# A change to a kernel

A Trainium2 kernel in raw Bass. Each change is traced through the code before it is run; then its result is given, and at the end why.

## The inputs

From the reference program:

~~~python
D_MODEL = 1024
BATCH = 1
SEQ = 512
DEPTH = 2
N_MEM = 256
EPS = 1e-6
HEAD_DIM = 128
RET_HEADS = D_MODEL // (2 * HEAD_DIM)
RET_DK = HEAD_DIM
RET_DV = HEAD_DIM
RET_CHUNK = 128
ROPE_BASE = 10000.0
HG_HEADS = D_MODEL // (2 * HEAD_DIM)
HG_DK = HEAD_DIM
HG_DV = HEAD_DIM
HG_CHUNK = 64
F_FLOOR = 1e-6
DSA_HEADS = D_MODEL // HEAD_DIM
DSA_HD = HEAD_DIM
DSA_BRANCHES = ((128, 1), (512, 4), (2048, 16))
DSA_BLOCK = 128
REL_BUCKETS = 32
REL_MAX_DIST = 2048
XA_HEADS = 4
XA_HD = D_MODEL // XA_HEADS
D_FF = ((8 * D_MODEL // 3 + 127) // 128) * 128
CONV_W = 3
N_EVEN = (DEPTH + 1) // 2
N_ODD = DEPTH // 2
EV_SIZES = (RET_HEADS * RET_DK, RET_HEADS * RET_DK, RET_HEADS * RET_DV, RET_HEADS * RET_DV,
            HG_HEADS * HG_DK, HG_HEADS * HG_DK, HG_HEADS * HG_DV, HG_HEADS * HG_DV)
EV_IN = sum(EV_SIZES)
EV_OUT = RET_HEADS * RET_DV + HG_HEADS * HG_DV
OD_IN = 3 * DSA_HEADS * DSA_HD
OD_OUT = DSA_HEADS * DSA_HD
HEAD_DIM_2 = 64
D_ATTN = D_MODEL // 2
def setup_inputs(seed=0):
    out = dict(first_inputs(seed))
    for name, value in second_inputs(seed + 1).items():
        if name != "x":
            out[name + "_2"] = value
    return out
def setup_inputs(seed=0):
    import zlib
    import numpy as np
    out = dict(_drawn_inputs(seed))
    spreads = {}
    factors = {'ev_ret_norm_g': 3.48,
     'ev_hg_norm_g': 3.3,
     'od_q_norm_g': 8.0,
     'od_k_norm_g': 8.0,
     'xa_norm_g': 8.0,
     'xa_mem_norm_g': 6.813,
     'xa_q_norm_g': 8.0,
     'xa_k_norm_g': 8.0,
     'ffn_conv_b': 4.454,
     'q_norm_g_2': 21.444,
     'k_norm_g_2': 8.0,
     'norm_ffn_g_2': 3.242,
     'pool_scale_2': 3.101}
    for name, (base, spread) in spreads.items():
        noise = np.random.default_rng([zlib.crc32(name.encode()), seed]).standard_normal(out[name].shape)
        drawn = base * np.exp(spread * noise) if base else spread * noise
        out[name] = jnp.asarray(drawn.astype(out[name].dtype))
    for name, factor in factors.items():
        out[name] = (out[name] * factor).astype(out[name].dtype)
    return out
~~~

## The kernel

This version passes the check below. Parts that the changes do not touch are left out, as marked.

~~~python
import contextlib
import math
import numpy as np
import concourse.bass as bass
from concourse import mybir
F32 = mybir.dt.float32
F32R = mybir.dt.float32r
I32 = mybir.dt.int32
ALU = mybir.AluOpType
ACT = mybir.ActivationFunctionType
AX = mybir.AxisListType
P = 128
S = 512
M = 256
D = 1024
KT = D // P
ST = S // P
# ... lines 18 to 32 left out
for _name, _n in (("mix", KT), ("q", 1), ("k", 1), ("cw", 6), ("ps", KT), ("ffn", KT)):
    P2[_name] = (sum(n for _, n in P2.values()), _n)
P2_N = sum(n for _, n in P2.values())
UNITS_1 = (70, 66)
UNITS_2 = 64
N_UNITS = sum(UNITS_1) + 2 * UNITS_2
# ... lines 39 to 44 stand in the diff
def tables():
    t = np.arange(S, dtype=np.float32)
    half = P // 2
    inv = (1.0 / (np.float32(10000.0) ** (np.arange(half, dtype=np.float32) / half))).astype(np.float32)
    ang = (t[None, :] * inv[:, None]).astype(np.float32).astype(np.float64)
    cos, sin = np.cos(ang), np.sin(ang)
# ... lines 51 to 83 left out
        self.base, self.off = 0, 0
# ... lines 85 to 90 left out
def wait(eng, sem, v):
    if not isinstance(v, int) or v > 0:
        eng.wait_ge(sem, v)
class Counts:
    def __init__(self, eng, chain_sem=None):
        self.eng, self.sem = eng, chain_sem
        self.job = Pos()
# ... lines 98 to 102 left out
        self.bc = Pos()
        self.nrm = Pos()
        self.row = Pos()
        self.lay = Pos()
# ... lines 107 to 113 left out
    def link(self, ins):
        ins.then_inc(self.sem, 1)
        self.chain.off += 1
        self.eng.wait_ge(self.sem, self.chain.v)
    @contextlib.contextmanager
    def repeat(self, n, **per):
        before = {k: (pos.base, pos.off) for k, pos in self.all.items()}
# ... lines 121 to 125 left out
        for k, (base, off) in before.items():
# ... lines 127 to 130 left out
def program(nc, a, out, scratch):
    ctx = contextlib.ExitStack()
    with ctx:
        WS_T = 44
        base = (nc.sbuf_base + 31) // 32 * 32
        ws = ctx.enter_context(nc.sbuf_tensor("ws", [P, WS_T, S], F32))
        assert nc.sbuf_base - base == WS_T * S * 4
        wsr = nc.alloc_sbuf_tensor_at("wsr", [P, WS_T, S], F32R, offset=base)
        def sb(name, shape, dt=F32):
            return ctx.enter_context(nc.sbuf_tensor(name, shape, dt))
        def sem(name):
            return ctx.enter_context(nc.semaphore(name))
# ... lines 143 to 160 left out
        fbc = sb("fbc", [8, 1])
# ... lines 162 to 165 left out
        rsb = sb("rsb", [P, 32])
        gqk = sb("gqk", [P, 6])
# ... lines 168 to 171 left out
        tick = sb("tick", [P, 1])
        G = ctx.enter_context(nc.psum_tensor("G", [P, 4, S], F32))
        psS = ctx.enter_context(nc.psum_tensor("psS", [P, 2, S], F32))
        psT = ctx.enter_context(nc.psum_tensor("psT", [P, 2, S], F32))
# ... lines 176 to 180 left out
        MEMT, MH, ML, KX, MV, XQ, XP, XPT = 0, 4, 8, 12, 16, 20, 28, 32
        OQ, OK, OV, OE, OP, OPT = 0, 8, 16, 24, 32, 36
        FQ, FK, FV, FP, CDEC, FNC, FPT, CX, CB, CC, PX_, PINV, PL = 0, 4, 8, 12, 42, 16, 24, 32, 34, 36, 38, 40, 42
        MG, GATE = 8, 16
# ... lines 185 to 193 left out
        xpt = flat(XPT, 4).rearrange("p (h k q) -> p h k q", h=2, k=2)
        ov = flat(OV, 8).rearrange("p (t c) -> p t c", c=D)
        opt = flat(OPT, 8).rearrange("p (h k q) -> p h k q", h=2, k=4)
        fpt = flat(FPT, 8).rearrange("p (h k q) -> p h k q", h=2, k=4)
# ... lines 198 to 203 left out
        raw_in = [sem("raw_in0"), sem("raw_in1")]
        wh_ready, wl_ready = sem("wh_ready"), sem("wl_ready")
        job_done, job_free, piece_done = sem("job_done"), sem("job_free"), sem("piece_done")
        act_read = sem("act_read")
        sq_ready, sq_used = sem("sq_ready"), sem("sq_used")
        ms_ready, rs_ready = sem("ms_ready"), sem("rs_ready")
        diag_ready, rb_ready = sem("diag_ready"), sem("rb_ready")
        tn_ready, nh_ready, nl_ready = sem("tn_ready"), sem("nh_ready"), sem("nl_ready")
        s_done, mx_ready, p_exp, p_ready = sem("s_done"), sem("mx_ready"), sem("p_exp"), sem("p_ready")
        t_done, pt_ready = sem("t_done"), sem("pt_ready")
        x_in, par_in, table_in = sem("x_in"), sem("par_in"), sem("table_in")
# ... lines 215 to 221 stand in the diff
        f_done, f_act, c_ready = sem("f_done"), sem("f_act"), sem("c_ready")
        ln_in, ln_ready = sem("ln_in"), sem("ln_ready")
        he_in, he_exp, hz_ready, hs_done, hm_ready = (sem("he_in"), sem("he_exp"), sem("hz_ready"),
                                                      sem("hs_done"), sem("hm_ready"))
        b33_in, b33_mask = sem("b33_in"), sem("b33_mask")
        bias_sub, bias_exp, bias_sum, bias_ln, bias_row, bias_out = (
            sem("bias_sub"), sem("bias_exp"), sem("bias_sum"), sem("bias_ln"),
            sem("bias_row"), sem("bias_out"))
        lb_sub, lb_exp = sem("lb_sub"), sem("lb_exp")
        act_y, act_g, ffn_h, ffn_ready = sem("act_y"), sem("act_g"), sem("ffn_h"), sem("ffn_ready")
        pd_ready, pdh_ready, pdl_ready = sem("pd_ready"), sem("pdh_ready"), sem("pdl_ready")
        cv_ready, cvh_ready, cvl_ready = sem("cv_ready"), sem("cvh_ready"), sem("cvl_ready")
        mg_ready, mgh_ready, mgl_ready = sem("mg_ready"), sem("mgh_ready"), sem("mgl_ready")
# ... lines 235 to 244 left out
        LAYER = dict(job=JOBS_2, unit=UNITS_2, sq=12, stat=4, bc=10, row=32, nrm=16, hd=FT // 2, piece=8,
                     lay=1, ar=14, mg=8, mh=4)
        block = ctx.enter_context(nc.Block())
        @block.sync
        def _(sp):
            sp.dma_start(x[:], a["x"]).then_inc(x_in, 16)
            for dst, s_ in ((par1[:], a["par1"]), (parx[:], a["parx"]), (par2[:], a["par2"]), (fb[:], a["fb"]),
                            (causal[:], a["causal"]), (hmask[:], a["hg_masks"])):
                sp.dma_start(dst, s_).then_inc(par_in, 16)
            for j in range(2):
                sp.dma_start(raw[:, j, :], a["units"][j]).then_inc(raw_in[j], 16)
            with sp.Fori(1, (N_UNITS + 2) // 2) as i:
                for j in range(2):
                    sp.wait_ge(wl_ready, i * 2 + (j - 1))
                    sp.dma_start(raw[:, j, :], a["units"][i * 2 + j]).then_inc(raw_in[j], 16)
            sp.wait_ge(job_free, JOBS_ALL + 2)
# ... lines 261 to 263 left out
        def _(pe):
# ... lines 265 to 267 left out
            def take_job():
                pe.wait_ge(job_free, c.job.v + 1)
            def end_job(mm):
                mm.then_inc(job_done, 1)
                c.job.off += 1
            def passes(o, w0, w1, op, k, cols, first, last, swap=False):
                u = c.unit.p
                for n, (w, h) in enumerate(((wH, op[0]), (wH, op[1]), (wL, op[0]))):
                    wt, mv = w[:, u, w0:w1], h[:, k, cols]
                    mm = pe.matmul(o, mv if swap else wt, wt if swap else mv,
                                   start=first and n == 0, stop=last and n == 2)
                return mm
# ... lines 280 to 329 left out
            def spread(w=S, lo=0, hi=P, bank=None):
                pe.wait_ge(diag_ready, c.bc.v + 1)
                pe.matmul(psT[lo:hi, c.bc.p if bank is None else bank, 0:w], ones[:, lo:hi],
                          diag[:, c.bc.p, 0:w], start=True, stop=True).then_inc(rb_ready, 1)
                c.bc.off += 1
            def residual(op, pieces=None, mem=False, operand=None, own_spread=True):
                for jj in range(4):
# ... lines 337 to 352 left out
                    if mem and jj == 1:
                        spread(w=M)
                    if jj:
                        stats("all", jj - 1)
                stats("all", 3)
                if own_spread:
                    spread()
# ... lines 360 to 387 stand in the diff
            pd_op = (wsr[:, PX_:PX_ + 2, :], wsr[:, PL:PL + 2, :])
            cv_op = (wsr[:, CC:CC + 2, :], wsr[:, CB:CB + 2, :])
            at_op = (wsr[:, FQ:FQ + 4, :], wsr[:, FK:FK + 4, :])
            def ffn():
                plain(h_op, operand=normed)
                plain(h_op)
# ... lines 394 to 416 left out
            for l in range(2):
                spread()
                if l == 0:
# ... lines 420 to 427 left out
                    pe.wait_ge(job_free, c.job.v + 2)
                    for s_ in range(18):
                        if s_ < 16:
                            h, jb = s_ // 4, s_ % 4
                            wait(pe, rp_ready, s_ - 1)
# ... lines 433 to 444 left out
                    pe.wait_ge(job_free, c.job.v + 2)
# ... lines 446 to 495 left out
                    residual(h_op, mem=True, operand=normed)
                    c.nrm.off += 8
                else:
                    for j in range(12):
                        if j < 8:
                            plain(h_op, operand=normed if j == 0 else None)
                        else:
# ... lines 503 to 519 stand in the diff
                    residual(h_op, mem=True)
                pe.wait_ge(nl_ready, c.nrm.v + 8)
                c.nrm.off += 8
                for j in range(8):
                    if j < 4:
                        plain(m_op, w=M)
# ... lines 526 to 533 left out
                        stats("pair", j - 1)
                c.nrm.off += 8
                stats("pair", 3)
                def score(r):
                    h, qt = r // ST, r % ST
                    for t in range(2):
# ... lines 540 to 551 stand in the diff
                residual(h_op)
                ffn()
            with c.repeat(2, **LAYER):
                spread()
                for j in range(10):
                    if j in (4, 5):
                        token_major(h_op)
                    else:
# ... lines 560 to 569 stand in the diff
                    if h % 2 == 0:
                        take_job()
                    mm = pe.matmul(G[:, c.job.p * 2 + h % 2, :], ident[0:8, h:h + 1].to_broadcast([8, P]),
# ... lines 573 to 592 stand in the diff
                for jj in range(4):
                    take_job()
                    for t in range(2):
                        o = 2 * jj + t
                        mm = passes(G[:, c.job.p * 2 + t, :], (KT + o) * P, (KT + o + 1) * P, pd_op, o // 4,
                                    slice(0, S), True, True)
                    end_job(mm)
# ... lines 600 to 602 left out
                pe.wait_ge(cvl_ready, c.lay.v - 3)
# ... lines 604 to 623 left out
        def _(act):
# ... lines 625 to 633 left out
            def step(read=None, unit=True):
                act.wait_ge(job_done, c.job.v + 1)
                g = G[:, c.job.p * 2:c.job.p * 2 + 2, :]
                if read:
                    read(g)
                c.job.off += 1
                if unit:
                    split(job_done, c.job.v)
# ... lines 642 to 645 left out
            def store(dst, func):
                def read(g):
                    activation(dst, g, func).then_inc(act_read, 1)
                    c.ar.off += 1
                return read
# ... lines 651 to 656 left out
            def residual(pieces=False, mem=None):
# ... lines 658 to 662 left out
                for jj in range(4):
# ... lines 664 to 669 left out
                    act.wait_ge(job_free, c.job.v + 2)
# ... lines 671 to 674 left out
            def attention(rows, nk, probs, exp, copy, out_h, per_job):
                n_out = 0
                def out():
                    nonlocal n_out
                    step(store(out_h(n_out), ACT.Copy), unit=False)
                    n_out += 1
                for s_ in range(rows + LAG):
                    if s_ < rows:
                        act.wait_ge(mx_ready, c.row.v + (s_ + 1))
                        exp(s_).then_inc(p_exp, 1)
                    r = s_ - LAG
# ... lines 686 to 693 stand in the diff
                c.lay.off += 1
            def exp_plain(r, p_):
                return activation(p_, p_, ACT.Exp, bias=mxt[:, r % 4:r % 4 + 1], accum_out=den[:, r % 4:r % 4 + 1])
            def copy_rows(pt, n):
                def copy(r):
                    h, qt = r // ST, r % ST
# ... lines 700 to 703 left out
            def ffn(l):
                def pair_step(i):
                    act.wait_ge(job_done, c.job.v + 1)
                    g = G[:, c.job.p * 2:c.job.p * 2 + 2, :]
                    if l is not None:
                        for t in range(2):
                            ins = activation(sq[:, 0, t, :], g[:, t, :], ACT.Identity,
                                             bias=col1(l, "cb", i * 2 + t) if isinstance(i, int) else
                                             par1[:, l, bass.ds(i * 2 + (P1["cb"][0] + t), 1)],
                                             scale=par1[:, l, bass.ds(i * 2 + (P1["cw"][0] + 2 * FT + t), 1)])
                        ins.then_inc(act_y, 1)
                        act.wait_ge(job_free, c.job.v + 3)
# ... lines 716 to 720 left out
                    act.wait_ge(job_free, c.job.v + 3)
# ... lines 722 to 749 left out
            for l in range(2):
                if l == 0:
# ... lines 752 to 781 left out
                    for m in range(2):
                        c.job.off += 1
                        act.wait_ge(job_free, c.job.v + 2)
# ... lines 785 to 815 left out
            with c.repeat(2, chain=2, **LAYER):
                heads(h_tiles)
                act.dma_start(ws[:, PINV:PINV + 2, :], a["pool_inv"].rearrange("p (a b) -> p a b", b=S))\
                    .then_inc(pinv_in, 16)
                for j in range(10):
                    step(square if j < 4 else None)
# ... lines 822 to 828 stand in the diff
                    step(unit=False)
                probs = lambda r: ws[:, FP + r % 4, 0:(r % ST + 1) * P]
                attention(32, None, probs, lambda r: exp_plain(r, probs(r)),
                          copy_rows(fpt, lambda r: r % ST + 1), lambda m: wsr[:, FQ + 2 * m:FQ + 2 * m + 2, :], 4)
                act.wait_ge(pd_ready, c.lay.v - 3)
# ... lines 834 to 837 left out
                def gates(second):
                    for jj in range(4):
                        def read(g):
                            if second:
                                act.wait_ge(job_free, c.job.v - 1)
# ... lines 843 to 846 left out
                act.wait_ge(cv_ready, c.lay.v - 3)
# ... lines 848 to 862 left out
        def _(dve):
# ... lines 864 to 871 left out
            def step(read=None, unit=True, act_too=False):
                dve.wait_ge(job_done, c.job.v + 1)
                if act_too:
                    dve.wait_ge(act_read, c.ar.v + 1)
                    c.ar.off += 1
                g = G[:, c.job.p * 2:c.job.p * 2 + 2, :]
                if read:
                    read(g)
                else:
                    dve.wait_ge(job_free, c.job.v + 2)
                    V.memset(tick[:], 0.0).then_inc(job_free, 1)
                c.job.off += 1
                if unit:
                    split()
            def store(dst, form=lambda g: g, mul=None):
                def read(g):
                    if mul is None:
                        V.tensor_copy(dst, form(g)).then_inc(job_free, 1)
                    else:
                        V.tensor_scalar(dst, form(g), mul, None, ALU.mult).then_inc(job_free, 1)
                return read
            quarters = lambda g: g.rearrange("p a (b c) -> p (a b) c", c=256)
            def squared(m, read):
                def both(g):
                    dve.wait_ge(sq_ready, c.sq.v + (m + 1))
                    read(g)
                return both
            def rstd(pairs, cols, count):
                c.sq.off += pairs
                dve.wait_ge(sq_used, c.sq.v)
                V.tensor_scalar(ms[:, 0:cols], st[:, 0:cols], 1.0 / count, EPS, ALU.mult, ALU.add).then_inc(ms_ready, 1)
                c.stat.off += 1
                dve.wait_ge(rs_ready, c.stat.v)
            def diagonal(cols):
                wait(dve, rb_ready, c.bc.v - 1)
                for tt, col in enumerate(cols):
                    ins = V.tensor_scalar(diag[:, c.bc.p, tt * P:tt * P + P], ident[:], rsb[:, col:col + 1], None, ALU.mult)
                ins.then_inc(diag_ready, 1)
                c.bc.off += 1
            def norm(src, gain, w=S):
                dve.wait_ge(rb_ready, c.bc.v)
                bank = (c.bc.off - 1) % 2
# ... lines 914 to 922 left out
            def residual(pieces=False, mem=None):
                for jj in range(4):
# ... lines 925 to 927 left out
                    def add(g):
                        V.tensor_tensor(x[:, 2 * jj:2 * jj + 2, :], x[:, 2 * jj:2 * jj + 2, :], g, ALU.add)\
                            .then_inc(job_free, 1)
# ... lines 931 to 936 left out
            def attention(rows, probs, row, out_h, out_l, per_job):
                n_out = 0
                def out():
                    nonlocal n_out
                    def tail(g):
                        V.tensor_tensor(out_l(n_out), g, out_h(n_out).bitcast(F32), ALU.subtract).then_inc(job_free, 1)
                    step(tail, unit=False, act_too=True)
                    n_out += 1
                for s_ in range(rows + 2):
                    if s_ < rows:
                        dve.wait_ge(s_done, c.row.v + (s_ + 1))
                        row(s_)
                    r = s_ - 1
                    if 0 <= r < rows:
# ... lines 951 to 958 stand in the diff
                c.lay.off += 1
            def row_max(r, src):
                return V.tensor_reduce(mxt[:, r % 4:r % 4 + 1], src, AX.X, ALU.max, negate=True)
            def ffn(l):
                def pair_step(i):
                    dve.wait_ge(job_done, c.job.v + 1)
                    g = G[:, c.job.p * 2:c.job.p * 2 + 2, :]
                    if l is not None:
                        dve.wait_ge(act_y, c.hd.v + 1)
                        for tap, lag in ((1, 1), (0, 2)):
                            for t in range(2):
                                w = par1[:, l, bass.ds(i * 2 + (P1["cw"][0] + tap * FT + t), 1)]
                                ins = V.scalar_tensor_tensor(sq[:, 0, t, lag:S], g[:, t, 0:S - lag], w,
# ... lines 972 to 974 left out
                        ins.then_inc(job_free, 1)
                    else:
                        dve.wait_ge(act_g, c.hd.v + 1)
                        dve.wait_ge(job_free, c.job.v + 2)
                        V.memset(tick[:], 0.0).then_inc(job_free, 1)
# ... lines 980 to 985 left out
                    V.tensor_tensor(sq[:, 1], sq[:, 0], g, ALU.mult).then_inc(job_free, 1)
# ... lines 987 to 993 left out
            dve.sem_inc(job_free, 2)
# ... lines 995 to 1000 left out
            def bias_rows():
                def whole(g):
                    V.tensor_copy(bb[:, 0:2, 0:S], g[0:8]).then_inc(job_free, 1)
                def rest(g):
                    V.tensor_copy(bb[:, 2, 0:S], g[0:8, 0, :])
                    V.tensor_copy(bb[:, :, S:E_W], g[0:8, 1, 0:3 * P].rearrange("p (b w) -> p b w", b=3))\
                        .then_inc(job_free, 1)
                step(whole, unit=False)
                step(rest, unit=False)
                dve.wait_ge(job_free, c.job.v + 2)
# ... lines 1011 to 1025 left out
            def bias_sums():
                dve.wait_ge(bias_exp, 1)
                c.link(V.tensor_tensor(bs, bb[:, 0, :], bb[:, 1, :], ALU.add))
                V.tensor_tensor(bs, bs, bb[:, 2, :], ALU.add).then_inc(bias_sum, 1)
# ... lines 1030 to 1036 left out
                V.tensor_tensor(bs, bs, bm, ALU.add).then_inc(bias_row, 1)
# ... lines 1038 to 1043 left out
            for l in range(2):
                if l == 0:
                    dve.wait_ge(table_in, 32)
                    dve.wait_ge(nl_ready, c.nrm.v)
                    def rotary(dst):
                        def read(g):
# ... lines 1050 to 1052 left out
                            ins = V.tensor_tensor(tn[p1], g[p0], rot_s[p0].unsqueeze(1).to_broadcast([64, 2, S]), ALU.mult)
# ... lines 1054 to 1057 left out
                    def forget(jj):
                        def read(g):
                            f2, k2 = ws[:, CUM + 2 * jj:CUM + 2 * jj + 2, :], ws[:, KEY + 2 * jj:KEY + 2 * jj + 2, :]
                            for t in range(2):
                                h = 2 * jj + t
                                ins = V.tensor_scalar(f2[:, t, :], f2[:, t, :], oml[:, h:h + 1], lb[:, h:h + 1],
# ... lines 1064 to 1090 left out
                    V.memset(tick[:], 0.0).then_inc(ln_in, 1)
                    n_out = 0
                    for s_ in range(17):
                        if s_ < 16:
                            h, jb = s_ // 4, s_ % 4
                            w = S - jb * P
                            dve.wait_ge(rs_done, s_ + 1)
# ... lines 1098 to 1102 left out
                    for h in range(4):
                        dve.wait_ge(mean_done, h + 1)
                        V.scalar_tensor_tensor(ws[:, XC + h, :], psS[:, h % 2, :], -1.0 / P, ws[:, OS + h, :],
                                               ALU.mult, ALU.add).then_inc(xc_ready, 1)
                    def head_norm(src, gain, gate):
                        rstd(2, 16, P)
                        first = c.bc.off
                        diagonal(range(4))
                        for h in range(4):
                            if h < 3:
                                diagonal(range(4 * h + 4, 4 * h + 8))
                            dve.wait_ge(rb_ready, c.bc.v - (1 if h < 3 else 0))
# ... lines 1115 to 1128 left out
                    def mask(lev):
                        for h in range(4):
# ... lines 1131 to 1134 left out
                            if lev == 0:
                                ins = V.tensor_tensor(d, b, hmask[:, 0:1, :].to_broadcast([P, 4, P]), ALU.mult)
                            elif lev < 6:
                                ins = V.copy_predicated(d, hmask[:, lev:lev + 1, :].bitcast(I32).to_broadcast([P, 4, P]), b)
                            elif lev == 6:
                                ins = V.tensor_copy(hsx1[:, h], b[:, 0:2, :])
                            else:
                                ins = V.tensor_copy(ws[:, SX2 + h, :], psS[:, n % 2, :])
                            ins.then_inc(hm_ready, 1)
                    for lev in range(8):
# ... lines 1145 to 1150 left out
                        if lev == 0:
                            v = cum.rearrange("p (n l) -> p n l", l=4)
                            ins = V.tensor_tensor(flat(ZB, 4).rearrange("p (n l) -> p n l", l=4), v,
                                                  v[:, :, 0:1].to_broadcast([P, 512, 4]), ALU.subtract)
                        else:
# ... lines 1156 to 1159 left out
                            if half < HG_CHUNK:
                                ins = V.tensor_tensor(z1, c1, end, ALU.subtract)
                            else:
                                ins = V.tensor_copy(z1, c1)
                        ins.then_inc(he_in, 1)
# ... lines 1165 to 1170 left out
                        if lev == 0:
                            V.tensor_tensor(flat(ZA, 4), flat(ZA, 4), key, ALU.mult)
                            ins = V.tensor_tensor(flat(ZB, 4), flat(ZB, 4), gq, ALU.mult)
                        else:
                            V.tensor_tensor(z0, z0, blocks(key, half)[0], ALU.mult)
                            ins = V.tensor_tensor(z1, z1, blocks(gq, half)[1], ALU.mult)
                        ins.then_inc(hz_ready, 1)
                    mask(7)
                    for m in range(2):
                        step(store(ws[:, OS2 + 2 * m:OS2 + 2 * m + 2, :]), unit=False)
                    head_norm(OS2, lambda h: colx("hg", h), GG)
# ... lines 1182 to 1203 stand in the diff
                        h, qt = r // ST, r % ST
                        c.link(V.scalar_tensor_tensor(probs(r), psS[:, r % 2, 0:(qt + 1) * P], rsq[:, r:r + 1],
                                                      ws[:, OE + h, (3 - qt) * P:S], ALU.mult, ALU.add))
                        row_max(r, probs(r)).then_inc(mx_ready, 1)
                    attention(32, probs, row, lambda m: hH[:, 2 * m:2 * m + 2, :], lambda m: hL[:, 2 * m:2 * m + 2, :], 2)
                residual(mem=l)
# ... lines 1210 to 1217 left out
                first = c.bc.off
                diagonal((0, 1))
                for j in range(4):
                    if j < 3:
                        diagonal((2 * j + 2, 2 * j + 3))
                    def queries(g):
                        for t in range(2):
                            ins = V.tensor_scalar(ws[:, XQ + 2 * j + t, :], g[:, t, :],
                                                  gqk[:, 1 + 2 * l + t:2 + 2 * l + t], None, ALU.mult)
                        ins.then_inc(job_free, 1)
                    step(squared(j, queries))
                    dve.wait_ge(rb_ready, c.bc.v - (1 if j < 3 else 0))
                    ins = V.tensor_tensor(kx[:, 2 * j:2 * j + 2, :], kx[:, 2 * j:2 * j + 2, :],
                                          psT[:, (first + j) % 2, 0:M].unsqueeze(1).to_broadcast([P, 2, M]), ALU.mult)
                ins.then_inc(kv_ready, 1)
                rstd(4, 16, 256)
                xprobs = lambda r: ws[:, XP + r % 4, 0:M]
                def row(r):
# ... lines 1236 to 1240 left out
                norm_x(lambda k: col1(l, "ffn", k))
                ffn(l)
                if l == 0:
                    norm_x(lambda k: col1(1, "mix", k))
            with c.repeat(2, chain=CHAIN_2, **LAYER) as l:
                c.link(V.tensor_copy(pc[:], par2[:, bass.ds(l, 1), :].rearrange("p a b -> p (a b)")))
# ... lines 1247 to 1282 stand in the diff
                    n = (qt + 1) * P
                    col = ((h // 2) * 4 + qt) * 2 + h % 2
                    c.link(V.scalar_tensor_tensor(probs(r), psS[:, r % 2, 0:n], rsq[:, col:col + 1],
                                                  ws[:, FNC + h, 0:n], ALU.mult, ALU.add))
                    own = ws[:, FP + r % 4, qt * P:n]
                    c.link(V.tensor_tensor(own, own, causal[:], ALU.add))
# ... lines 1289 to 1291 left out
                for jj in range(4):
                    def pools(g):
                        for t in range(2):
                            ins = V.tensor_scalar(ws[:, MG + 2 * jj + t, :], g[:, t, :], col2("ps", 2 * jj + t), None, ALU.mult)
                        ins.then_inc(job_free, 1)
                    step(pools, unit=jj == 3)
                for jj in range(4):
                    def gated(g):
                        o = ws[:, MG + 2 * jj:MG + 2 * jj + 2, :]
                        V.tensor_tensor(o, o, ws[:, GATE + 2 * jj:GATE + 2 * jj + 2, :], ALU.mult).then_inc(job_free, 1)
                    if jj == 0:
                        dve.wait_ge(job_free, c.job.v + 2)
# ... lines 1304 to 1306 left out
                for tap, lag in ((2, 0), (1, 1), (0, 2)):
                    for t in range(2):
                        w = col2("cw", tap * 2 + t)
                        if lag == 0:
                            ins = V.tensor_scalar(y[:, t, :], z[:, t, :], w, None, ALU.mult)
                        else:
                            ins = V.scalar_tensor_tensor(y[:, t, lag:S], z[:, t, 0:S - lag], w, y[:, t, lag:S],
# ... lines 1314 to 1318 left out
                dve.wait_ge(cvh_ready, c.lay.v - 3)
                V.tensor_tensor(wsr[:, CB:CB + 2, :], y, wsr[:, CC:CC + 2, :].bitcast(F32), ALU.subtract)\
                    .then_inc(cvl_ready, 1)
                def branch(unit):
                    for jj in range(4):
                        def gated(g):
                            dve.wait_ge(mg_ready, c.mg.v + 1)
                            V.tensor_tensor(sq[:, c.mg.p], ws[:, GATE + 2 * jj:GATE + 2 * jj + 2, :], g, ALU.mult)\
                                .then_inc(job_free, 1)
# ... lines 1328 to 1338 left out
        def _(pool):
# ... lines 1340 to 1349 left out
            def rstd(dst, cols):
                pool.wait_ge(ms_ready, c.stat.v + 1)
                W.tensor_tensor(dst[:, 0:cols], ms[:, 0:cols], neghalf[:].to_broadcast([P, cols]), ALU.pow)\
                    .then_inc(rs_ready, 1)
                c.stat.off += 1
# ... lines 1355 to 1369 left out
                    c.hd.off += 1
            norm()
            for l in range(2):
                if l == 0:
                    for m in range(2):
# ... lines 1375 to 1382 stand in the diff
                rstd(rsq, 16)
                norm()
                ffn()
                if l == 0:
                    norm()
            c.job.off = sum(JOBS_1)
            c.lay.off = 3
# ... lines 1390 to 1397 stand in the diff
                u, pa, pb = ws[:, PX_:PX_ + 2, :], sq[:, 0], sq[:, 1]
                for src, dst, lag in ((u, pa, 1), (pa, pb, 2), (pb[:, 1:2, :], pa[:, 1:2, :], 4),
                                      (pa[:, 1:2, :], pb[:, 1:2, :], 8)):
                    n = src.shape[1]
                    c.link(W.tensor_tensor(dst[:, :, 0:lag], src[:, :, 0:lag],
                                           ones[:, 0:lag].unsqueeze(1).to_broadcast([P, n, lag]), ALU.mult))
                    c.link(W.tensor_tensor(dst[:, :, lag:S], src[:, :, lag:S], src[:, :, 0:S - lag], ALU.add))
# ... lines 1405 to 1409 left out
                pool.wait_ge(pdh_ready, c.lay.v - 2)
# ... lines 1411 to 1416 left out
                def merge(last):
                    for jj in range(4):
                        pool.wait_ge(job_free, c.job.v + 3)
                        o = ws[:, MG + 2 * jj:MG + 2 * jj + 2, :]
                        W.tensor_tensor(o, o, sq[:, c.mg.p], ALU.add).then_inc(mg_ready, 1)
# ... lines 1422 to 1441 left out
def _units(w, width=256):
    return [_unit(w, 0, w.shape[0] // P, c, c + width) for c in range(0, w.shape[1], width)]
def _out_units(w):
    return [_unit(w, k0, k1, c, c + 256) for c in range(0, D, 256) for k0, k1 in ((0, 8), (8, 16), (16, 22))]
def _in_units(w):
    half = w.shape[1] // 2
    return [u for c in range(0, half, 256) for u in (_unit(w, 0, KT, c, c + 256), _unit(w, 0, KT, half + c, half + c + 256))]
def kernel(**inputs):
    import concourse.bacc as bacc
    from concourse.bass_utils import run_bass_kernel_spmd as run
# ... lines 1452 to 1464 stand in the diff
            both[64 * (g % 2):64 * (g % 2) + 64, D + 256 * g:D + 256 * g + 256] = i["pool_w_2"][l, g]
        units.append(both)
        gates = w[:, 2568:]
        units += _units(gates[:, 2 * D:]) + _units(gates[:, D:2 * D])
        units += _units(i["w_conv_out_2"][l], D)
        units += _units(gates[:, 0:D]) + _units(i["w_attn_out_2"][l], 512)
# ... lines 1471 to 1495 left out
~~~

## The check

Each version is built for the chip and then run in the instruction-level simulator with its race detector on. The run must end, and the outputs must be finite and agree with the reference within bounds. A version can fail by a data race, a semaphore race, a deadlock, NaN or inf, wrong values, a read of memory that it has not written, or a refusal by the build. The simulator fills memory that was never written with NaN and refuses most reads of bytes that still belong to an earlier tile.

## Change 1, to the kernel above

~~~diff
--- before.py
+++ after.py
@@ -39,6 +39,7 @@
 JOBS_1 = (72, 66)
 JOBS_2 = 70
 LAG = 3
+PV_LAG = 5
 HG_CHUNK = 64
 E_W = 640
 CHAIN_2, CHAIN_P = 103, 12
@@ -215,7 +216,7 @@
         mem_in, e_in, pinv_in = sem("mem_in"), sem("e_in"), sem("pinv_in")
         consts = sem("consts")
         dve_chain, act_chain, pool_chain = sem("dve_chain"), sem("act_chain"), sem("pool_chain")
-        kv_ready = sem("kv_ready")
+        kv_ready, keys_ready = sem("kv_ready"), sem("keys_ready")
         out_done = sem("out_done")
         rs_done, rp_ready = sem("rs_done"), sem("rp_ready")
         mean_done, xc_ready = sem("mean_done"), sem("xc_ready")
@@ -360,28 +361,26 @@
             def attention(rows, nk, probs, score, pv, per_job, scores_read):
                 pe.wait_ge(kv_ready, c.lay.v + 1)
                 pe.wait_ge(ms_ready, c.stat.v)
-                def head(h):
-                    pe.wait_ge(pt_ready, c.row.v + (h + 1) * ST)
-                    if h % per_job == 0:
-                        take_job()
-                    mm = pv(h)
-                    if h % per_job == per_job - 1:
-                        end_job(mm)
-                for s_ in range(rows + LAG):
+                for s_ in range(rows + PV_LAG):
                     if s_ < rows:
                         wait(pe, scores_read, c.row.v + (s_ - 1))
                         score(s_).then_inc(s_done, 1)
                     r = s_ - LAG
-                    if r >= 0:
+                    if 0 <= r < rows:
                         pe.wait_ge(p_ready, c.row.v + (r + 1))
                         wait(pe, pt_ready, c.row.v + (r - 1))
                         for kt in range(nk(r)):
                             mm = pe.transpose(psT[:, r % 2, kt * P:kt * P + P], probs(r)[:, kt * P:kt * P + P],
                                               ident[:])
                         mm.then_inc(t_done, 1)
-                        if r % ST == 0 and r >= ST:
-                            head(r // ST - 1)
-                head(rows // ST - 1)
+                    r = s_ - PV_LAG
+                    if r >= 0:
+                        pe.wait_ge(pt_ready, c.row.v + (r + 1))
+                        if r % (ST * per_job) == 0:
+                            take_job()
+                        mm = pv(r // ST, r % ST)
+                        if r % (ST * per_job) == ST * per_job - 1:
+                            end_job(mm)
                 c.row.off += rows
                 c.lay.off += 1
             h_op, m_op, a_op = (hH, hL), (mH, mL), (aH, aL)
@@ -503,17 +502,18 @@
                             token_major(h_op)
                         if 1 <= j <= 8:
                             stats("tile", (j - 1) % 4)
+                        if 5 <= j <= 8:
+                            spread()
+                            spread()
                     c.nrm.off += 8
-                    for h in range(8):
-                        spread()
                     def score(r):
                         h, qt = r // ST, r % ST
                         return pe.matmul(psS[:, r % 2, 0:(qt + 1) * P], ws[:, OQ + h, qt * P:qt * P + P],
                                          ws[:, OK + h, 0:(qt + 1) * P], start=True, stop=True)
-                    def pv(h):
-                        for kt in range(ST):
-                            mm = pe.matmul(G[:, c.job.p * 2 + h % 2, kt * P:S], ov[:, kt, h * P:h * P + P],
-                                           opt[:, h % 2, kt, kt * P:S], start=(kt == 0), stop=(kt == ST - 1))
+                    def pv(h, qt):
+                        for kt in range(qt + 1):
+                            mm = pe.matmul(G[:, c.job.p * 2 + h % 2, qt * P:qt * P + P], ov[:, kt, h * P:h * P + P],
+                                           opt[:, h % 2, kt, qt * P:qt * P + P], start=(kt == 0), stop=(kt == qt))
                         return mm
                     attention(32, lambda r: r % ST + 1, lambda r: ws[:, OP + r % 4, :], score, pv, 2, mx_ready)
                     pe.wait_ge(job_free, c.job.v + 2)
@@ -540,12 +540,12 @@
                         mm = pe.matmul(psS[:, r % 2, 0:M], ws[:, XQ + 2 * h + t, qt * P:qt * P + P],
                                        kx[:, 2 * h + t, :], start=(t == 0), stop=(t == 1))
                     return mm
-                def pv(h):
+                def pv(h, qt):
                     for t in range(2):
                         for kt in range(2):
-                            mm = pe.matmul(G[:, c.job.p * 2 + t, :],
+                            mm = pe.matmul(G[:, c.job.p * 2 + t, qt * P:qt * P + P],
                                            xv[:, kt, h * 256 + t * P:h * 256 + t * P + P],
-                                           xpt[:, h % 2, kt, :], start=(kt == 0), stop=(kt == 1))
+                                           xpt[:, h % 2, kt, qt * P:qt * P + P], start=(kt == 0), stop=(kt == 1))
                     return mm
                 attention(16, lambda r: 2, lambda r: ws[:, XP + r % 4, 0:M], score, pv, 1, p_exp)
                 pe.wait_ge(job_free, c.job.v + 2)
@@ -560,10 +560,14 @@
                         plain(h_op, operand=normed if j == 0 else None)
                     if 1 <= j <= 4:
                         stats("half", (j - 1) % 2, npairs=2)
+                    if 5 <= j <= 8:
+                        for b in range(2):
+                            spread(lo=64 * b, hi=64 * b + 64, bank=j % 2)
                 c.nrm.off += 8
                 take_unit()
+                pe.wait_ge(job_free, c.job.v + 1)
                 for k in range(KT):
-                    mm = passes(psT[:, 0, :], k * P, k * P + P, h_op, k, slice(0, S), k == 0, k == KT - 1)
+                    mm = passes(psT[:, 1, :], k * P, k * P + P, h_op, k, slice(0, S), k == 0, k == KT - 1)
                 mm.then_inc(f_done, 1)
                 pe.wait_ge(c_ready, c.lay.v - 2)
                 for h in range(8):
@@ -573,20 +577,18 @@
                                    ws[0:8, CDEC, :], start=True, stop=True)
                     if h % 2 == 1:
                         end_job(mm)
-                for b in range(8):
-                    spread(lo=64 * (b % 2), hi=64 * (b % 2) + 64, bank=(b // 2) % 2)
                 def score(r):
                     h, qt = r // ST, r % ST
                     lo = 64 * (h % 2)
                     return pe.matmul(psS[:, r % 2, 0:(qt + 1) * P],
                                      ws[lo:lo + 64, FQ + h // 2, qt * P:qt * P + P],
                                      ws[lo:lo + 64, FK + h // 2, 0:(qt + 1) * P], start=True, stop=True)
-                def pv(h):
+                def pv(h, qt):
                     lo = 64 * (h % 2)
-                    for kt in range(ST):
-                        mm = pe.matmul(G[lo:lo + 64, c.job.p * 2 + (h // 2) % 2, kt * P:S],
-                                       ws[:, FV + kt, h * 64:h * 64 + 64], fpt[:, h % 2, kt, kt * P:S],
-                                       start=(kt == 0), stop=(kt == ST - 1))
+                    for kt in range(qt + 1):
+                        mm = pe.matmul(G[lo:lo + 64, c.job.p * 2 + (h // 2) % 2, qt * P:qt * P + P],
+                                       ws[:, FV + kt, h * 64:h * 64 + 64], fpt[:, h % 2, kt, qt * P:qt * P + P],
+                                       start=(kt == 0), stop=(kt == qt))
                     return mm
                 attention(32, lambda r: r % ST + 1, lambda r: ws[:, FP + r % 4, :], score, pv, 4, mx_ready)
                 pe.wait_ge(pdl_ready, c.lay.v - 3)
@@ -686,8 +688,8 @@
                     if r >= 0:
                         act.wait_ge(t_done, c.row.v + (r + 1))
                         copy(r).then_inc(pt_ready, 1)
-                    h = (s_ - LAG - 1) // ST - 1
-                    if s_ % ST == (LAG + 1) % ST and h >= 0 and h % per_job == per_job - 1:
+                    h = (s_ - PV_LAG) // ST - 1
+                    if (s_ - PV_LAG) % ST == 0 and h >= 0 and h % per_job == per_job - 1:
                         out()
                 out()
                 c.row.off += rows
@@ -822,7 +824,7 @@
                 act.wait_ge(f_done, c.lay.v - 2)
                 act.wait_ge(job_free, c.job.v + 2)
                 ft = lambda n: ws[0:8, FNC + n, :]
-                c.link(activation(ft(0), psT[0:8, 0, :], ACT.Abs, bias=fbc[:, 0:1]))
+                c.link(activation(ft(0), psT[0:8, 1, :], ACT.Abs, bias=fbc[:, 0:1]))
                 c.link(activation(ft(1), ft(0), ACT.Exp, scale=-1.0))
                 activation(ft(2), ft(1), ACT.Ln, bias=1.0).then_inc(f_act, 1)
                 for n in range(4):
@@ -951,8 +953,8 @@
                         dve.wait_ge(p_exp, c.row.v + (r + 1))
                         c.link(V.reciprocal(rden[:, r % 4:r % 4 + 1], den[:, r % 4:r % 4 + 1]))
                         V.tensor_scalar(probs(r), probs(r), rden[:, r % 4:r % 4 + 1], None, ALU.mult).then_inc(p_ready, 1)
-                    h = (s_ - LAG - 1) // ST - 1
-                    if s_ % ST == (LAG + 1) % ST and h >= 0 and h % per_job == per_job - 1:
+                    h = (s_ - PV_LAG) // ST - 1
+                    if (s_ - PV_LAG) % ST == 0 and h >= 0 and h % per_job == per_job - 1:
                         out()
                 out()
                 c.row.off += rows
@@ -1182,22 +1184,29 @@
                 else:
                     for j in range(12):
                         if j < 4:
-                            step(squared(j, store(ws[:, OQ + 2 * j:OQ + 2 * j + 2, :], mul=gqk[:, 0:1])))
+                            step(squared(j, store(ws[:, OK + 2 * j:OK + 2 * j + 2, :])))
                         elif j < 8:
                             if j == 4:
                                 rstd(4, 32, P)
-                            step(squared(j - 4, store(ws[:, OK + 2 * (j - 4):OK + 2 * (j - 4) + 2, :])))
+                                first = c.bc.off
+                                diagonal(range(4))
+                                diagonal(range(4, 8))
+                            step(squared(j - 4, store(ws[:, OQ + 2 * (j - 4):OQ + 2 * (j - 4) + 2, :], mul=gqk[:, 0:1])))
                         else:
                             step(store(ov[:, :, (j - 8) * 256:(j - 8) * 256 + 256], quarters))
+                        if 5 <= j <= 8:
+                            dve.wait_ge(rb_ready, c.bc.v)
+                            for h in (2 * j - 10, 2 * j - 9):
+                                ins = V.tensor_tensor(ws[:, OK + h, :], ws[:, OK + h, :], psT[:, (first + h) % 2, :], ALU.mult)
+                            if j < 8:
+                                for h in (2 * j - 8, 2 * j - 7):
+                                    diagonal(range(4 * h, 4 * h + 4))
+                            else:
+                                ins.then_inc(keys_ready, 1)
                     rstd(4, 32, P)
-                    first = c.bc.off
-                    diagonal(range(4))
-                    for h in range(8):
-                        if h < 7:
-                            diagonal(range(4 * h + 4, 4 * h + 8))
-                        dve.wait_ge(rb_ready, c.bc.v - (1 if h < 7 else 0))
-                        ins = V.tensor_tensor(ws[:, OK + h, :], ws[:, OK + h, :], psT[:, (first + h) % 2, :], ALU.mult)
-                    ins.then_inc(kv_ready, 1)
+                    dve.wait_ge(keys_ready, 1)
+                    dve.wait_ge(job_free, c.job.v + 2)
+                    V.memset(tick[:], 0.0).then_inc(kv_ready, 1)
                     dve.wait_ge(e_in, 16)
                     probs = lambda r: ws[:, OP + r % 4, 0:(r % ST + 1) * P]
                     def row(r):
@@ -1247,36 +1256,40 @@
                 V.tensor_copy(fbc[:], fb[:, bass.ds(l, 1)])
                 V.tensor_scalar(gqk[:, 5:6], col2("q", 0), col2("k", 0), 64 ** -0.5, ALU.mult, ALU.mult)
                 norm_x(lambda k: col2("mix", k))
+                k_cols = lambda b: [((b // 2) * 4 + tt) * 2 + b % 2 for tt in range(4)]
                 for j in range(10):
                     if j < 2:
-                        step(squared(j, store(ws[:, FQ + 2 * j:FQ + 2 * j + 2, :], mul=gqk[:, 5:6])))
+                        step(squared(j, store(ws[:, FK + 2 * j:FK + 2 * j + 2, :])))
                     elif j < 4:
                         if j == 2:
                             rstd(2, 32, 64)
-                        step(squared(j - 2, store(ws[:, FK + 2 * (j - 2):FK + 2 * (j - 2) + 2, :])))
+                            diagonal(k_cols(0))
+                            diagonal(k_cols(1))
+                        step(squared(j - 2, store(ws[:, FQ + 2 * (j - 2):FQ + 2 * (j - 2) + 2, :], mul=gqk[:, 5:6])))
                     elif j < 6:
                         step(store(ws[:, FV:FV + 4, (j - 4) * 256:(j - 4) * 256 + 256], quarters))
                     else:
                         step(store(ws[:, CX + 2 * (j - 6):CX + 2 * (j - 6) + 2, :]))
+                    if 5 <= j <= 8:
+                        dve.wait_ge(rb_ready, c.bc.v)
+                        ins = V.tensor_tensor(ws[:, FK + j - 5, :], ws[:, FK + j - 5, :], psT[:, j % 2, :], ALU.mult)
+                        if j < 8:
+                            diagonal(k_cols(2 * j - 8))
+                            diagonal(k_cols(2 * j - 7))
+                        else:
+                            ins.then_inc(keys_ready, 1)
                 rstd(2, 32, 64)
                 ft = lambda n: ws[0:8, FNC + n, :]
                 dve.wait_ge(f_act, c.lay.v - 2)
-                c.link(V.tensor_scalar(ft(3), psT[0:8, 0, :], fbc[:, 0:1], 0.0, ALU.add, ALU.min))
+                c.link(V.tensor_scalar(ft(3), psT[0:8, 1, :], fbc[:, 0:1], 0.0, ALU.add, ALU.min))
                 c.link(V.tensor_tensor(ft(3), ft(3), ft(2), ALU.subtract))
                 V.tensor_tensor_scan(ws[0:8, CDEC, :], ones[0:8, 0:1].to_broadcast([8, S]), ft(3), 0.0,
                                      ALU.mult, ALU.add).then_inc(c_ready, 1)
                 for m in range(4):
                     step(store(ws[:, FNC + 2 * m:FNC + 2 * m + 2, :], mul=-1.0), unit=False)
-                k_cols = lambda b: [((b // 2) * 4 + tt) * 2 + b % 2 for tt in range(4)]
-                diagonal(k_cols(0))
-                diagonal(k_cols(1))
-                for t in range(4):
-                    if t < 3:
-                        diagonal(k_cols(2 * t + 2))
-                        diagonal(k_cols(2 * t + 3))
-                    dve.wait_ge(rb_ready, c.bc.v - (2 if t < 3 else 0))
-                    ins = V.tensor_tensor(ws[:, FK + t, :], ws[:, FK + t, :], psT[:, t % 2, :], ALU.mult)
-                ins.then_inc(kv_ready, 1)
+                dve.wait_ge(job_free, c.job.v + 2)
+                dve.wait_ge(keys_ready, c.lay.v - 1)
+                V.memset(tick[:], 0.0).then_inc(kv_ready, 1)
                 probs = lambda r: ws[:, FP + r % 4, 0:(r % ST + 1) * P]
                 def row(r):
                     h, qt = r // ST, r % ST
@@ -1375,8 +1388,8 @@
                         rstd(rsb, 16)
                         tails(h_h[4 * m:4 * m + 4], h_l[4 * m:4 * m + 4])
                 else:
+                    rstd(rsb, 32)
                     rstd(rsq, 32)
-                    rstd(rsb, 32)
                 norm(m_h, m_l, M)
                 norm()
                 rstd(rsb, 8)
@@ -1390,8 +1403,8 @@
             c.sq.off, c.bc.off, c.row.off, c.piece.off = 0, 0, 0, 0
             with c.repeat(2, chain=CHAIN_P, job=JOBS_2, stat=4, nrm=16, hd=FT // 2, lay=1, mg=8, mh=4):
                 norm()
+                rstd(rsb, 32)
                 rstd(rsq, 32)
-                rstd(rsb, 32)
                 pool.wait_ge(job_free, c.job.v + 12)
                 pool.wait_ge(kv_ready, c.lay.v + 1)
                 pool.wait_ge(pinv_in, (c.lay.v - 2) * 16)
@@ -1452,13 +1465,14 @@
     i = {k: np.asarray(v) for k, v in inputs.items()}
     units = []
     for l in range(2):
-        units += _units(i["ev_w_in"][0] if l == 0 else i["od_w_in"][0])
+        od = i["od_w_in"][0]
+        units += _units(i["ev_w_in"][0]) if l == 0 else _units(od[:, D:2 * D]) + _units(od[:, 0:D]) + _units(od[:, 2 * D:])
         units += _units(i["ev_w_out"][0] if l == 0 else i["od_w_out"][0])
         units += _units(i["xa_w_kv"][l]) + _units(i["xa_w_q"][l]) + _units(i["xa_w_o"][l])
         units += _in_units(i["ffn_w_in"][l]) + _out_units(i["ffn_w_out"][l])
     for l in range(2):
         w = i["w_in_2"][l]
-        units += _units(w[:, 0:1536]) + _units(w[:, 1544:2568])
+        units += _units(w[:, 512:1024]) + _units(w[:, 0:512]) + _units(w[:, 1024:1536]) + _units(w[:, 1544:2568])
         both = np.zeros((P, UNIT), np.float32)
         both[:, 0:D].reshape(P, KT, P)[:, :, 0:8] = w[:, 1536:1544].reshape(KT, P, 8).transpose(1, 0, 2)
         for g in range(4):
~~~

### Trace

1. Hunks in order.
- `PV_LAG = 5` and semaphore `keys_ready` are added.
- PE `attention`: the per-head `head(h)` becomes a per-row `pv(h, qt)` two trips after the transpose.
- Layer 1 PE: eight `spread()` calls move into trips j=5..8, and `pv` goes to one quarter of a G bank.
- Cross attention `pv`: quarter columns too.
- Repeat PE: spreads move to j=5..8 with `bank=j % 2`; the forget matmul moves to `psT[:, 1, :]` behind `job_free`; `pv` goes to quarters.
- ACT: `out()` timing, and the Abs reads psT bank 1.
- DVE: `out()` timing; K is stored before Q in both layer kinds, K scaling moves into the job loop, and `kv_ready` moves to a tick memset.
- Pool: `rsb` before `rsq`.
- Host: K weight columns before Q.

2. Host against stores. `od[:, D:2 * D]` gives four 256-wide K units, and jobs 0..3 store to OK. Q units feed jobs 4..7, stored to OQ times `gqk[:,0:1]`. The second program takes columns 512:1024 first, for jobs 0,1 into FK, then 0:512 into FQ times `gqk[:,5:6]`. Unit counts are unchanged. The first DVE `rstd` now covers K and pool answers it with `rsb`; the second fills `rsq`. Diagonals read `rsb` and rows read `rsq`. Consistent.

3. Layer 1, spreads against diagonals. DVE at j=4: `rstd` waits `sq_used`, supplied by PE's stats after job 4. It then makes diagonals 0 and 1 before step 4. The second waits `rb_ready` at the old count only, so it needs no new spread. PE at j=5 runs job 5 (job 3 is freed), stats, then two spreads. DVE does step 5, waits `rb_ready >= c.bc.v`, scales heads 0,1 and makes diagonals 2,3. Trip 6: heads 2,3 and diagonals 4,5. Trip 8: heads 6,7, no diagonals, `keys_ready`. That is 8 diagonals and 8 spreads. Does a DVE wait need a later DVE step? Spread j needs only job j and diagonals from trip j-1. No cycle.

4. Can a spread overwrite psT still being read? Spreads of trip 6 wait for `diag_ready` of diagonals issued after heads 0,1 were scaled. The Trainium skill states VectorE's queue is strict FIFO and updates fire on completion. Both diag slots are free, since DVE waited for both spreads. Is the K tile complete when scaled? Job 3's store, heads 6,7, is covered by PE's `job_free` wait at job 5 (count base+6, four releases plus the initial 2), long before the spreads of trip 8. Closed.

5. Do the earlier spreads hit `st`? Its definition at lines 176 to 180 is left out. `pe.wait_ge(ms_ready, c.stat.v)` stands immediately before scores, which write psS. Transposes into psT come only after DVE rows, which DVE issues after its `rstd`, so that wait would be needless for psT. The old f matmul also wrote all of psT bank 0 with no `ms_ready` wait. The printed lines point to psS. This stays inferred, since the definition is unseen.

6. Repeat layers. Diagonals `k_cols(0)`, `k_cols(1)` are made at j=2 after PE's stats of two pairs. Trip 5: spreads to partitions 0:64 and 64:128 of bank 1, DVE reads `psT[:, 1]` for FK tile 0 and makes k_cols(2),(3). Trip 6 bank 0, tile 1; trip 7 bank 1, tile 2; trip 8 bank 0, tile 3. The two `start=True` spreads touch different quadrants, so neither clears the other. Trip 7's write to bank 1 follows a diagonal made after trip 5's read. Eight of each; `bc=10` per layer stays.

7. The forget matmul writes bank 1. Is trip 7's read over? `pe.wait_ge(job_free, c.job.v + 1)` with c.job at B+10 asks B+11, nine releases, hence job 8's store. DVE issued that store after scaling tile 2 from bank 1. Trip 8's read may still run, but in bank 0. ACT's Abs and DVE's `ft(3)` both read bank 1, and DVE waits `f_act` first. The first transpose overwrites bank 0 only after `kv_ready`.

8. `kv_ready` coverage. In the repeat, DVE waits `job_free, c.job.v + 2`, so all FNC stores and the four broadcast jobs are over. CDEC and PL are both tile 42: pool waits for `kv_ready` before its pooling work, and for `pdh_ready` before it writes PL. `keys_ready >= c.lay.v - 1`: lay starts at 3, giving 2, which is layer 1's increment plus this layer's; next iteration 3. Layer 1 waits 1. One producer and ordered increments leave no ambiguity. DVE's `c.link` count is unchanged, so 103 stands.

9. `attention` by hand, 32 rows, two heads per job. s=5: transpose 2, then pv row 0 waits `pt_ready` 1 and `take_job`. s=12: pv row 7, `end_job`. s=13: ACT and DVE have h=(13-5)//4-1=1, so `out()`. Later outs come at 21 and 29, and the final one is head 7: four outs, four jobs. Per_job 4: s=21 and final. Cross attention, 16 rows: outs at 9, 13, 17 and final; DVE's range ends at s=17, ACT's at 18, so both include 17. PE ends at s=36 with pv row 31; `0 <= r < rows` stops transposes at row 31.

10. Deadlock there? In cross attention, job h is taken at s=4h+5 and needs job h-2 released at DVE trip 4h+1. That trip needs score 4h+1 and ACT's copy 4h-2, whose transpose PE issues at its trip 4h+1. Both precede the blocked point. DVE's out of job h at trip 4h+9 needs pv row 4h+3 at PE trip 4h+8. Closed.

11. Reuse of the transposed halves. Copy of row 4h+8 rewrites the half of head h. It waits for transpose 4h+8 at trip 4h+11; pv row 4h+3 was issued at trip 4h+8. The Trainium skill states matmuls complete in program order, so the read is over. The fpt output overwrites FQ and FK tiles 0,1 after `job_done` at trip 20; scores of rows 0..15 are earlier. Tiles 2,3 are overwritten only by the final out.

12. Written bits. Each quarter group starts with kt=0 and ends before the next `start=True` in its bank. That start clears bits for the whole bank but keeps data, so finished quarters survive. Causal coverage is kt<=qt, exactly the `r % ST + 1` tiles transposed. The cross `pv` completes t=0 before t=1, in separate banks. Earlier triangular sums give the same values.

13. Weighing. No fault is found. The riskiest access is the forget matmul in psT bank 1 while K scaling is still under way, closed by `pe.wait_ge(job_free, c.job.v + 1)` and bank parity. What remains is the unseen placement of `st` and unseen bodies of `split` and `stats`. The forecast is a pass.

Verdict before the run: it passes the check (chance of passing: 82 in 100).

### Result

The version passed the check.

## Why change 1 passed

A near version failed with a data race:

~~~text
PsumBankConflict: PSUM bank conflict (core 0): PE WRITE(psT) and the earlier DVE READ(psT) both use PSUM bank 6, partitions 0-31, and nothing orders them: the earlier instruction is DVE instruction #1030 and engine PE is only synchronized with DVE instructions through #1029.
Prior Instruction I-14174 : DVE TensorTensor wait:S[rb_ready]>=R[DVE_tmp_14171] out=[dt.float32@ws_set+3584:[[22528, 128], [1, 512]]] in=[dt.float32@ws_set+3584:[[22528, 128], [1, 512]], dt.float32@psT_set:[[1024, 128], [1, 512]]] op=AluOpType.mult  update:S[keys_ready]++1
[cut]
~~~

From that version to this one:

~~~diff
--- before.py
+++ after.py
@@ -568,5 +568,5 @@
                 pe.wait_ge(job_free, c.job.v + 1)
                 for k in range(KT):
-                    mm = passes(psT[:, 0, :], k * P, k * P + P, h_op, k, slice(0, S), k == 0, k == KT - 1)
+                    mm = passes(psT[:, 1, :], k * P, k * P + P, h_op, k, slice(0, S), k == 0, k == KT - 1)
                 mm.then_inc(f_done, 1)
                 pe.wait_ge(c_ready, c.lay.v - 2)
@@ -825,5 +825,5 @@
                 act.wait_ge(job_free, c.job.v + 2)
                 ft = lambda n: ws[0:8, FNC + n, :]
-                c.link(activation(ft(0), psT[0:8, 0, :], ACT.Abs, bias=fbc[:, 0:1]))
+                c.link(activation(ft(0), psT[0:8, 1, :], ACT.Abs, bias=fbc[:, 0:1]))
                 c.link(activation(ft(1), ft(0), ACT.Exp, scale=-1.0))
                 activation(ft(2), ft(1), ACT.Ln, bias=1.0).then_inc(f_act, 1)
@@ -1282,5 +1282,5 @@
                 ft = lambda n: ws[0:8, FNC + n, :]
                 dve.wait_ge(f_act, c.lay.v - 2)
-                c.link(V.tensor_scalar(ft(3), psT[0:8, 0, :], fbc[:, 0:1], 0.0, ALU.add, ALU.min))
+                c.link(V.tensor_scalar(ft(3), psT[0:8, 1, :], fbc[:, 0:1], 0.0, ALU.add, ALU.min))
                 c.link(V.tensor_tensor(ft(3), ft(3), ft(2), ALU.subtract))
                 V.tensor_tensor_scan(ws[0:8, CDEC, :], ones[0:8, 0:1].to_broadcast([8, S]), ft(3), 0.0,
~~~

The easiest place to break is the forget matmul, which now runs while the last K tile may still be scaling. In the repeat layers DVE scales `FK + j - 5` from `psT[:, j % 2, :]`, so trip 7 reads bank 1 and trip 8 reads bank 0. Before the matmul PE waits for `c.job.v + 1`. With the job count at B+10 that is B+11: the initial 2 plus nine releases, up to job 8's store. DVE issues that store after trip 7's read but before trip 8's, so bank 1 is free and bank 0 is not.

`psT[:, 1, :]` keeps it right. The near version wrote `psT[:, 0, :]`. Its message names a DVE read that updates `keys_ready`, at ws offset 3584. As 3584 / 512 = 7 = FK + 3, this is trip 8's read of bank 0. PE was synchronized only through #1029, one short of #1030. The message states the rule: nothing orders the two accesses to one bank. The PSUM page calls such an overlap a hardware error.

The ACT and DVE readers moved to bank 1 with the matmul. The old code spread K after the forget work, behind `c_ready`, so bank 0 was safe there. Transposes reach bank 0 only after `kv_ready`, which follows DVE's `keys_ready` wait.

The trace in hindsight. The forecast was right. Step 7 decided it: "nine releases, hence job 8's store" and "Trip 8's read may still run, but in bank 0" recount correctly, and the near version's message confirms the second. The recount covers the outs at 13, 21, 29 and the end, the last `pv` at trip 36, CDEC and PL both at tile 42, and `keys_ready` reaching 2 and then 3.

Step 5 guessed where `st` lies; the pass shows no fault from it but does not print its place. Step 3 rested on the left-out body of `stats`, and step 13 left `split` open. The pass leaves no checker fault there. Step 10 worked through cross attention only; the run, which ended, settles the other two.

To carry over. When bank-alternating PSUM reads are moved into a job loop, count which reads the next writer's semaphore wait really covers, and check that the writer uses the bank of the last covered read rather than that of the uncovered one.
